# A change to a kernel

A Trainium2 kernel in Tile. Each change is traced through the code before it is run; then its result is given, and at the end why.

## The inputs

From the reference program:

~~~python
D_MODEL = 1024
BATCH = 1
SEQ = 2048
DEPTH = 1
DEC_BATCH = 8
DEC_SEQ = 16
PAST_LEN = 1024
CHUNK = 64
HEAD_DIM = 64
A_HEADS = 6
A_LEFT_CHUNKS = 8
A_REACH = A_LEFT_CHUNKS * CHUNK
REL_CLIP = 128
B_HEADS = 6
B_KV_HEADS = 2
B_GROUP = B_HEADS // B_KV_HEADS
B_WINDOW = 128
B_LEFT_CHUNKS = B_WINDOW // CHUNK
B_REACH = B_LEFT_CHUNKS * CHUNK
M_HEADS = 4
N_MEM = 256
A_W = A_HEADS * HEAD_DIM
B_W = B_HEADS * HEAD_DIM
B_KVW = B_KV_HEADS * HEAD_DIM
M_W = M_HEADS * HEAD_DIM
D_MIX = A_W + B_W + M_W
SPLIT_SIZES = (A_W, A_W, A_W, A_W, B_W, B_KVW, B_KVW, B_W, M_W, M_W)
D_IN = sum(SPLIT_SIZES)
EPS = 1e-6
NEG = -1e30
SCALE = HEAD_DIM ** -0.5
kernel_name = "hybrid_chunk_streaming_encoder_step"
_drawn_inputs = setup_inputs
def setup_inputs(seed: int = 0) -> dict:
    key = jax.random.key(seed)
    ks = jax.random.split(key, 17)
    f32 = jnp.float32
    la = min(A_REACH, PAST_LEN)
    lb = min(B_REACH, PAST_LEN)
    return {
        "x_prompt": jax.random.normal(ks[0], (BATCH, SEQ, D_MODEL), f32),
        "x_sample": jax.random.normal(ks[1], (DEC_BATCH, DEC_SEQ, D_MODEL), f32),
        "cache_a_k": jax.random.normal(ks[2], (DEPTH, DEC_BATCH, la, A_HEADS, HEAD_DIM), f32),
        "cache_a_v": jax.random.normal(ks[3], (DEPTH, DEC_BATCH, la, A_HEADS, HEAD_DIM), f32),
        "cache_b_k": jax.random.normal(ks[4], (DEPTH, DEC_BATCH, lb, B_KV_HEADS, HEAD_DIM), f32),
        "cache_b_v": jax.random.normal(ks[5], (DEPTH, DEC_BATCH, lb, B_KV_HEADS, HEAD_DIM), f32),
        "cache_mem_k": jax.random.normal(ks[6], (DEPTH, DEC_BATCH, N_MEM, M_HEADS, HEAD_DIM), f32),
        "cache_mem_v": jax.random.normal(ks[7], (DEPTH, DEC_BATCH, N_MEM, M_HEADS, HEAD_DIM), f32),
        "mem_prompt": jax.random.normal(ks[8], (BATCH, N_MEM, D_MODEL), f32),
        "g_pre": 1.0 + 0.02 * jax.random.normal(ks[9], (DEPTH, D_MODEL), f32),
        "w_in": jax.random.normal(ks[10], (DEPTH, D_MODEL, D_IN), f32) * D_MODEL ** -0.5,
        "rel_bias_a": 0.1 * jax.random.normal(ks[11], (DEPTH, A_HEADS, 2 * REL_CLIP + 1), f32),
        "sink_b": 0.5 * jax.random.normal(ks[12], (DEPTH, B_HEADS), f32),
        "g_mem": 1.0 + 0.02 * jax.random.normal(ks[13], (DEPTH, D_MODEL), f32),
        "w_mem_kv": jax.random.normal(ks[14], (DEPTH, D_MODEL, 2 * M_W), f32) * D_MODEL ** -0.5,
        "w_out": jax.random.normal(ks[15], (DEPTH, D_MIX, D_MODEL), f32) * D_MIX ** -0.5,
        "g_post": 1.0 + 0.02 * jax.random.normal(ks[16], (DEPTH, D_MODEL), f32),
    }
def setup_inputs(seed=0):
    import zlib
    import numpy as np
    out = dict(_drawn_inputs(seed))
    spreads = {}
    factors = {'rel_bias_a': 3.373, 'sink_b': 6.093, 'g_mem': 2.743, 'g_post': 4.04}
    for name, (base, spread) in spreads.items():
        noise = np.random.default_rng([zlib.crc32(name.encode()), seed]).standard_normal(out[name].shape)
        drawn = base * np.exp(spread * noise) if base else spread * noise
        out[name] = __import__('jax').numpy.asarray(drawn.astype(out[name].dtype))
    for name, factor in factors.items():
        out[name] = (out[name] * factor).astype(out[name].dtype)
    return out
~~~

## The kernel

This version passes the check below. Parts that the changes do not touch are left out, as marked.

~~~python
from contextlib import ExitStack
import numpy as np
import concourse.bass as bass
from concourse import mybir
from concourse._compat import with_exitstack
from concourse.masks import make_identity
F32 = mybir.dt.float32
F32R = mybir.dt.float32r
BF16 = mybir.dt.bfloat16
AF = mybir.ActivationFunctionType
ALU = mybir.AluOpType
AX = mybir.AxisListType
PSUM = bass.MemoryType.PSUM
DRAM = bass.MemoryType.DRAM
D = 1024
KB = D // 128
SEQ = 2048
NG = 4
GR = 512
NB = 8
NS = 16
EPS = 1e-6
BIG = 1e30
SCALE = 0.125
PASSES = ((0, 0), (1, 0), (0, 1))
W_TILES = [("q", 6), ("g", 6), ("q", 7), ("g", 7), ("v", 0, 0), ("v", 0, 1),
# ... lines 27 to 29 left out
LAST, EARLY = 2, 2
ORDERS = ("M0 M1 V0 Pa0 Sa0 Aa0 Pa1 Pb0 Aa1 K0 V1 Sb0 N0 Sa1 Ab0 Pb1 Ab1 Sb1 Pb2 Ab2 Pa2 Sb2 Sa2 Aa2 L0 Q0 Q1 C0",
# ... lines 32 to 34 left out
W_AT = {name: i for i, name in enumerate(W_TILES)}
@with_exitstack
def encoder_step(ctx, tc, x_p, x_s, xT0, xT, mem, memT, wt, wm, g_pre, g_mem, g_post, rel_rev, sink,
                 ckaT, cva, ckbT, cvb, ckmT, cvm, nb_b, nb_bs, mask_new, sel,
                 y_p, y_s, akT, av, bkT, bv, mkT, mv, akTs, avs, bkTs, bvs):
    nc = tc.nc
    pe, act, dve, pool, sp = nc.tensor, nc.scalar, nc.vector, nc.gpsimd, nc.sync
    cst = ctx.enter_context(tc.tile_pool(name="cst", bufs=1))
    wrawp = ctx.enter_context(tc.tile_pool(name="wrawp", bufs=3))
    whlp = ctx.enter_context(tc.tile_pool(name="whlp", bufs=3))
    xp = ctx.enter_context(tc.tile_pool(name="xp", bufs=2))
    nbp = ctx.enter_context(tc.tile_pool(name="nbp", bufs=2))
    sbp = ctx.enter_context(tc.tile_pool(name="sbp", bufs=5))
    cp_ = ctx.enter_context(tc.tile_pool(name="cp", bufs=1))
    bcp = ctx.enter_context(tc.tile_pool(name="bcp", bufs=1))
    stp = ctx.enter_context(tc.tile_pool(name="stp", bufs=4))
    p_mm = ctx.enter_context(tc.tile_pool(name="p_mm", bufs=2, space=PSUM))
    p_s = ctx.enter_context(tc.tile_pool(name="p_s", bufs=1, space=PSUM))
    p_t = ctx.enter_context(tc.tile_pool(name="p_t", bufs=3, space=PSUM))
    p_o = ctx.enter_context(tc.tile_pool(name="p_o", bufs=1, space=PSUM))
    drp = ctx.enter_context(tc.tile_pool(name="drp", bufs=1, space=DRAM))
    xn = cst.tile([128, 10240], F32R, name="xn")
    sh = cst.tile([128, 10496], F32R, name="sh")
    mo = cst.tile([128, 5, KB, 128], F32, name="mo")
    qr = cst.tile([128, 3840], F32R, name="qr")
    gr = cst.tile([128, 1536], F32, name="gr")
    xnT = {0: xn.rearrange("p (a k r) -> p a k r", a=2, k=KB),
           1: xn[:, :8192].rearrange("p (a k r) -> p a k r", a=2, k=KB)}
    qslots = {0: [qr[:, 1920 * i:1920 * i + 1920].rearrange("p (a r) -> p a r", a=3) for i in range(2)],
              1: [t.rearrange("p (a r) -> p a r", a=3) for t in (qr[:, :1536], qr[:, 1536:3072], xn[:, 8192:9728])]}
    gslots = {0: [gr[:, 640 * i:640 * i + 640] for i in range(2)], 1: [gr[:, 512 * i:512 * i + 512] for i in range(3)]}
    mom = mo[:, 4].rearrange("p (f a) b -> p f a b", f=2)
    def region(off, *dims):
        n = int(np.prod(dims))
        ap = sh[:, off:off + n]
        names = "abcde"[:len(dims)]
        if len(dims) > 1:
            pat = " ".join(names)
            ap = ap.rearrange(f"p ({pat}) -> p {pat}", **dict(zip(names[1:], dims[1:])))
        return ap
    keys = region(0, 2, 1664)
    kslot = [keys[:, :, 128 + 512 * i:640 + 512 * i] for i in range(3)]
    pslot = [region(7424 + 1024 * i, 2, 512) for i in range(3)]
    mixhl = region(0, 5, 2, KB, 128)
    memhl = region(0, 2, KB, 256)
    mixlast = xn[:, :8192].rearrange("p (i a k r) -> p i a k r", i=4, a=2, k=KB)
    turn = {"p": 0, "s": 0, "q": 0, "g": 0, "d": 0, "u": 0, "m": 0}
    def vregion(slot):
        return sh[:, 3328 + 1024 * slot:4352 + 1024 * slot].rearrange("p (a b) -> p a b", b=256)
    ident = cst.tile([128, 128], F32, name="ident")
    make_identity(nc, ident)
    ones = cst.tile([128, 128], F32, name="ones")
    dve.memset(ones, 1.0)
    rsn = cst.tile([128, 512], F32, name="rsn")
    expo = cst.tile([128, 8], F32, name="expo")
    act.activation(expo, ones[:, :8], AF.Copy, scale=-0.5)
    gpre = cst.tile([128, KB], F32, name="gpre")
    gmem = cst.tile([128, KB], F32, name="gmem")
    sk = cst.tile([128, 6], F32, name="sk")
    nsk = cst.tile([128, 6], F32, name="nsk")
    sks = cst.tile([128, 3], F32, name="sks")
    nsks = cst.tile([128, 3], F32, name="nsks")
    selt = cst.tile([128, 2], F32, name="selt")
    mK = cst.tile([128, 2, 2, 256], F32R, name="mK")
    mV = cst.tile([128, 2, 2, 256], F32R, name="mV")
    qd = [cst.tile([128, 256], F32, name=f"qd{i}") for i in range(2)]
    skew_d = drp.tile([6, 128 * 768], F32, name="skew_d")
    e_d = drp.tile([6, 768], F32, name="e_d")
    kctx_d = [drp.tile([128, 2, 512], F32, name=f"kctx{i}") for i in range(6)]
    vctx_d = [drp.tile([128, 4, 256], F32, name=f"vctx{i}") for i in range(6)]
    def load_w(src, hl=None):
        raw = wrawp.tile([128, 1024], F32, tag="wraw", name="wraw")
        if hl is None:
            hl = whlp.tile([128, 2, 1024], F32R, tag="whl", name="whl")
        eng = (dve, pool)[turn["s"] % 2 if turn["s"] > 2 else 0]
        for m in [slice(0, 1024)] if turn["s"] else [slice(0, 512), slice(512, 1024)]:
            sp.dma_start(out=raw[:, m], in_=src[:, m])
            act.activation(hl[:, 0, m], raw[:, m], AF.Copy)
            eng.tensor_tensor(hl[:, 1, m], raw[:, m], hl[:, 0, m].bitcast(F32), ALU.subtract)
        turn["s"] += 1
        return hl
    def weights(*name):
        return load_w(wt[W_AT[name]])
    def rms_scale(ss, n, rstd):
        dve.tensor_scalar(rstd[:, :n], ss[:, :n], 1.0 / D, EPS, ALU.mult, ALU.add)
        pool.tensor_tensor(rstd[:, :n], rstd[:, :n], expo[:, :n], ALU.pow)
    def row_scales(rows):
        n = len(rows)
        st = stp.tile([128, 16], F32, tag="nst", name="nst", bufs=3)
        for i, src in enumerate(rows):
            xt = xp.tile([128, D], F32, tag="x", name="xt")
            sp.dma_start(out=xt, in_=src)
            act.activation(xt, xt, AF.Square, accum_out=st[:, i:i + 1])
        rms_scale(st, n, st[:, 8:16])
        return st[:, 8:8 + n]
    def row_factors(rstd, n):
        rb = p_mm.tile([128, 512], F32, tag="mm", name="rb") if n == 4 else p_s.tile([128, 1024], F32, tag="s", name="rb")
        dg = xp.tile([128, 640], F32, tag="xk", name="dg", bufs=2)
        for i in range(n):
            d = dg[:, i * 128:(i + 1) * 128]
            dve.tensor_scalar(d, ident, rstd[:, i:i + 1], None, ALU.mult)
            pe.matmul(rb[:, i * 128:(i + 1) * 128], ones, d, start=True, stop=True)
        return rb
    def scaled(rb, colsrc, gvec, dst, R):
        for k in range(KB):
            xk = colsrc(k)[:, :R]
            dve.scalar_tensor_tensor(xk, xk, gvec[:, k:k + 1], rb[:, :R], ALU.mult, ALU.mult)
            split(dst[:, 0, k, :R], dst[:, 1, k, :R], xk, eng=(dve, pool)[k % 2])
    def loaded(src, R):
        xk = xp.tile([128, 640], F32, tag="xk", name="xk", bufs=2)
        sp.dma_start(out=xk[:, :R], in_=src)
        return xk
    def project_T(w, src, c0, n, ps=None):
        if ps is None:
            ps = p_mm.tile([128, 512], F32, tag="mm", name="psT")
        i = 0
        for k in range(KB):
            for a, b in ((0, 0), (0, 1), (1, 0)):
                pe.matmul(ps[:, :n], w[:, a, k * 128:(k + 1) * 128], src[:, b, k, c0:c0 + n],
                          start=(i == 0), stop=(i == 23))
                i += 1
        return ps
    def project_N(ws, stat, ks=range(KB)):
        ps = p_mm.tile([128, 512], F32, tag="mm", name="psN")
        for k in ks:
            w = ws[k // 4]
            for i, (a, b) in enumerate(PASSES):
                pe.matmul(ps[:, :256], stat(a, k), w[:, b, (k % 4) * 256:(k % 4 + 1) * 256],
                          start=(k == ks[0] and i == 0), stop=(k == ks[-1] and i == 2))
        return ps
    def split(hi, lo, src, scale=None, eng=dve):
        if scale is None:
            act.activation(hi, src, AF.Copy)
            eng.tensor_tensor(lo, src, hi.bitcast(F32), ALU.subtract)
        else:
            act.activation(hi, src, AF.Copy, scale=scale)
            dve.scalar_tensor_tensor(lo, src, scale, hi.bitcast(F32), ALU.mult, ALU.subtract)
    def split_q(q, c, ps):
        for h in range(2):
            m, x = slice(64 * h, 64 * h + 64), slice(64 - 64 * h, 128 - 64 * h)
            act.activation(q[m, h, c], ps[m], AF.Copy, scale=-SCALE)
            dve.scalar_tensor_tensor(q[m, 2, c], ps[m], -SCALE, q[m, h, c].bitcast(F32), ALU.mult, ALU.subtract)
            (act.copy if h else dve.tensor_copy)(q[x, h, c], q[m, h, c].bitcast(F32))
    def split_k(kt, c, ps):
        for h in range(2):
            m, x = slice(64 * h, 64 * h + 64), slice(64 - 64 * h, 128 - 64 * h)
            act.activation(kt[m, h, c], ps[m], AF.Copy)
            dve.tensor_tensor(kt[x, h, c], ps[m], kt[m, h, c].bitcast(F32), ALU.subtract)
    def split_v(slots, i, ps, scale=None):
        for s, v in enumerate(slots):
            src = ps[:, 128 * s:128 * s + 128].rearrange("p (h d) -> p h d", h=2)
            hi = v[:, i, :].rearrange("p (a d) -> p a d", d=64)[:, 0:4:3, :]
            lo = v[:, i, :].rearrange("p (a d) -> p a d", d=64)[:, 1:3, :]
            split(hi, lo, src, scale)
    def scores(out, q, h, qc, segs):
        r = slice(64 * h, 64 * h + 64)
        for c, kt, kc, n in segs:
            pe.matmul(out[:, c:c + n], q[:, h, qc:qc + 128], kt[:, h, kc:kc + n], start=True, stop=False)
            pe.matmul(out[:, c:c + n], q[r, 2, qc:qc + 128], kt[r, h, kc:kc + n], start=False, stop=True)
    def transposed_p(blocks):
        pt = p_t.tile([128, 512], F32, tag="pt", name="pt")
        for i, b in enumerate(blocks):
            pe.transpose(pt[:, i * 128:(i + 1) * 128], b, ident)
        n = 128 * len(blocks)
        dst = pslot[1 + turn["p"] % 2 if turn["m"] else turn["p"] % 3]
        turn["p"] += 1
        split(dst[:, 0, :n], dst[:, 1, :n], pt[:, :n])
        return dst
    def attend(o, items, first):
        n = 2 * len(items)
        i = 0
        for v, pt, c, w, oc in items:
            for part in range(2):
                pe.matmul(o[:, oc:oc + w], v, pt[:, part, c:c + w], start=(first and i == 0), stop=(i == n - 1),
                          skip_group_check=True)
                i += 1
    def merge(o, h, col, dst, n):
        m, x = slice(64 * h, 64 * h + 64), slice(64 - 64 * h, 128 - 64 * h)
        act.activation(dst[m, :n], o[x, col:col + n], AF.Copy)
        dve.tensor_tensor(dst[m, :n], o[m, col:col + n], dst[m, :n], ALU.add)
    def store_T(dst, ps, n, scale=1.0):
        t = sbp.tile([128, 640], F32, tag="sb", name="stgT")
        act.activation(t[:, :n], ps, AF.Copy, scale=scale)
        sp.dma_start(out=dst, in_=t[:, :n])
    def memory_load():
        t = [xp.tile([128, D], F32, tag="x", name="mT") for _ in range(2)]
        for j in range(2):
            sp.dma_start(out=t[j].rearrange("p (k r) -> p k r", r=256), in_=memT[:, 4 * j:4 * j + 4])
        return [t[k // 4][:, (k % 4) * 256:(k % 4 + 1) * 256] for k in range(KB)]
    def memory_rows(cols):
        for k in range(KB):
            act.activation(memhl[:, 0, k], cols[k], AF.Copy, scale=gmem[:, k:k + 1])
            dve.scalar_tensor_tensor(memhl[:, 1, k], cols[k], gmem[:, k:k + 1], memhl[:, 0, k].bitcast(F32),
                                     ALU.mult, ALU.subtract)
        ss = p_o.tile([128, 512], F32, tag="o", name="ssm")
        total = nbp.tile([128, 640], F32, tag="nb", name="sqm")
        for k in range(0, KB, 2):
            t = total if k == 0 else nbp.tile([128, 640], F32, tag="nb", name="sqm1")
            for j in range(2):
                act.activation(t[:, 256 * j:256 * j + 256], cols[k + j], AF.Square)
            if k:
                pool.tensor_tensor(total[:, :512], total[:, :512], t[:, :512], ALU.add)
        for i in range(4):
            pe.matmul(ss[:, 2 * (i % 2):2 * (i % 2) + 2], total[:, i * 128:(i + 1) * 128], ones[:, 0:2],
                      start=(i == 0), stop=(i == 3), skip_group_check=True)
        st = cst.tile([128, 8], F32, name="nstm")
        rms_scale(ss[:, 0:4].rearrange("p (a b) -> p a b", b=2)[:, :, 0], 2, st)
        return st
    def memory_keys(st):
        rk = sbp.tile([128, 640], F32, tag="sb", name="rk")[:, :256]
        act.activation(rk, row_factors(st, 2)[:, :256], AF.Copy)
        for p in range(2):
            w = load_w(wm[p])
            ps = project_T(w, memhl, 0, 256)
            t = sbp.tile([128, 640], F32, tag="sb", name="mkn")[:, :256]
            dve.tensor_tensor(t, ps[:, :256], rk, ALU.mult)
            split_k(mK[:, p], slice(0, 256), t)
            sp.dma_start(out=mkT[p], in_=t)
        ws = [load_w(wm[2]), load_w(wm[3])]
# ... lines 254 to 257 left out
    def toeplitz(h, n, c0, c1):
        return skew_d[h, 127:127 + 767 * 128].rearrange("(p c) -> p c", c=767)[:n, c0:c1]
    def biases():
        sp.dma_start(out=sk, in_=sink.partition_broadcast(128))
        sp.dma_start(out=selt, in_=sel)
        dve.tensor_scalar(nsk, sk, -1.0, None, ALU.mult)
        for j in range(3):
            dve.tensor_scalar(sks[:, j:j + 1], selt[:, 0:1], sk[:, j:j + 1], None, ALU.mult)
            dve.scalar_tensor_tensor(sks[:, j:j + 1], selt[:, 1:2], sk[:, 3 + j:4 + j], sks[:, j:j + 1],
                                     ALU.mult, ALU.add)
        dve.tensor_scalar(nsks, sks, -1.0, None, ALU.mult)
        er = nbp.tile([128, 640], F32, tag="nb", name="er")
        sp.dma_start(out=er[0:6, 0:257], in_=rel_rev)
        ee = gr[:, 768:1536]
        dve.memset(ee[0:6, 0:768], 0.0)
        dve.tensor_scalar(er[0:6, 0:257], er[0:6, 0:257], -1.0, None, ALU.mult)
        dve.tensor_scalar(ee[0:6, 0:511], ee[0:6, 0:511], er[0:6, 0:1], None, ALU.add)
        dve.tensor_copy(ee[0:6, 511:767], er[0:6, 0:256])
        sp.dma_start(out=e_d, in_=ee[0:6, 0:768])
    def bands():
        for h in range(6):
            sp.dma_start(out=skew_d[h].rearrange("(p c) -> p c", c=768), in_=e_d[h].partition_broadcast(128))
    def sample_attn(f, Q, G, kts, vts, ncach, new, bias, skcol):
# ... lines 281 to 283 left out
        o = p_o.tile([128, 512], F32, tag="o", name="so")
        for hf in range(2):
            qh = Q[:, 128 * hf:128 * hf + 128]
            s = p_s.tile([128, 1024], F32, tag="s", name="ss")
            for b in range(4):
                pe.matmul(s[32 * b:32 * b + 32, o0:o0 + ncach], qh[:, 32 * b:32 * b + 32], kts(hf, b),
                          start=True, stop=True, skip_group_check=True)
            if new:
                pe.matmul(s[:, 512:576], qh, new[0][:, 64 * hf:64 * hf + 64], start=True, stop=True)
            st = stp.tile([128, 16], F32, tag="st", name="sst")
            sb = sbp.tile([128, 640], F32, tag="sb", name="ssb")
            if bias is not None:
                dve.tensor_tensor_reduce(sb[:, :nk], s[:, o0:o0 + nk], bias[:, :nk], 1.0,
                                         3.0e38 if skcol is None else nsks[:, skcol:skcol + 1],
                                         ALU.add, ALU.min, st[:, 0:1])
                act.activation(sb[:, :nk], sb[:, :nk], AF.Exp, bias=st[:, 0:1], scale=-1.0, accum_out=st[:, 1:2])
            else:
                dve.tensor_reduce(st[:, 0:1], s[:, :nk], AX.X, ALU.min)
                act.activation(sb[:, :nk], s[:, :nk], AF.Exp, bias=st[:, 0:1], scale=-1.0, accum_out=st[:, 1:2])
            if skcol is not None:
# ... lines 304 to 306 left out
            pT = sbp.tile([128, 640], F32, tag="sb", name="spT")
            oh = o[:, 128 * hf:128 * hf + 128]
            if new:
                rr = slice(64 * hf, 64 * hf + 64)
                pt = p_t.tile([128, 512], F32, tag="pt", name="spt")
                pe.transpose(pt[:64, :128], sb[:, ncach:ncach + 64], ident)
                act.activation(pT[rr, 512:640], pt[:64, :128], AF.Copy)
            pt = p_t.tile([128, 512], F32, tag="pt", name="spt")
            for t in range(nt):
                pe.transpose(pt[:, t * 128:(t + 1) * 128], sb[:, t * 128:(t + 1) * 128], ident)
            act.activation(pT[:, :nt * 128], pt[:, :nt * 128], AF.Copy)
            if new:
                pe.matmul(oh, pT[rr, 512:640], new[1][rr], start=True, stop=False, skip_group_check=True)
            for t in range(nt):
                for b in range(4):
                    c = t * 128 + 32 * b
                    pe.matmul(oh[32 * b:32 * b + 32], pT[:, c:c + 32], vts(hf, b, t), start=(t == 0 and not new),
                              stop=(t == nt - 1), skip_group_check=True)
            on = sb[:, :128]
            dve.tensor_scalar(on, oh, st[:, 3:4], 0.5, ALU.mult, ALU.mult)
            pt = p_t.tile([128, 512], F32, tag="pt", name="spt")
            pe.transpose(pt[:, :128], on, ident)
            for h in range(2):
                r, c0 = slice(64 * h, 64 * h + 64), 64 * hf
                dve.tensor_tensor(mo[r, 4, f, c0:c0 + 64].rearrange("p (e s) -> p e s", s=16),
                                  pt[r, :128].rearrange("p (e c s) -> p e c s", c=2, s=16)[:, :, h],
                                  G[r, 512 + c0:576 + c0].rearrange("p (e s) -> p e s", s=16), ALU.mult)
    def spare_load(i, src):
        t = mo[:, 0:4, 3 * i:3 * i + 2]
        sp.dma_start(out=t, in_=src.rearrange("p (b a k) -> p b a k", b=4, a=2))
        return t.rearrange("p b a k -> p b (a k)")
    def sample_m(pr, Q, G):
        kth, vt = [], []
        for hf in range(2):
            kth.append(spare_load(hf, ckmT[pr, hf]))
            t = xp.tile([128, D], F32, tag="x", name="vtm")
            sp.dma_start(out=t, in_=cvm[pr, hf])
            vt.append(t.rearrange("p (b t d) -> p b t d", b=4, t=2))
        sample_attn(6 + pr, Q, G, lambda hf, b: kth[hf][:, b], lambda hf, b, t: vt[hf][:, b, t],
                    256, None, None, None)
    def group_rows(g):
        return [x_p[g * GR + i * 128:g * GR + (i + 1) * 128] for i in range(4)] + ([x_s] if g == 0 else [])
    def next_scales(g):
        rb = row_factors(row_scales(group_rows(g)), 4)
        act.activation(rsn, rb, AF.Copy)
    def load_rows(g):
        t = {}
        def column(k):
            if g == 1 or k in (0, 1):
                return loaded(xT[g - 1, :, k], 512)
            if k % 2 == 0:
                t[0] = xp.tile([128, D], F32, tag="x", name="xk2")
                sp.dma_start(out=t[0].rearrange("p (k r) -> p k r", k=2), in_=xT[g - 1, :, k:k + 2])
            return t[0][:, 512 * (k % 2):512 * (k % 2) + 512]
        scaled(rsn, column, gpre, xnT[1], 512)
    def first_rows():
        xm = mo.rearrange("p a b c -> p (a b c)").rearrange("p (k r) -> p k r", k=KB)
        sums = [xp.tile([128, 640], F32, tag="xk", name="sq", bufs=2) for _ in range(2)]
        wg = None
        for k in range(KB):
            sp.dma_start(out=xm[:, k], in_=xT0[:, k])
            if k == 0:
                sp.dma_start(out=gpre, in_=g_pre)
                wq = weights("q", 6)
            if k == 3:
                wg = weights("g", 6)
            act.activation(xnT[0][:, 0, k], xm[:, k], AF.Copy, scale=gpre[:, k:k + 1])
            dve.scalar_tensor_tensor(xnT[0][:, 1, k], xm[:, k], gpre[:, k:k + 1], xnT[0][:, 0, k].bitcast(F32),
                                     ALU.mult, ALU.subtract)
        for k in range(KB):
            total = sums[k % 2]
            t = total if k < 2 else nbp.tile([128, 640], F32, tag="nb", name="sq1")
            if k in (0, 1, 2):
                pool.tensor_tensor(t, xm[:, k], xm[:, k], ALU.mult)
            else:
                act.activation(t, xm[:, k], AF.Square)
            if k > 1:
                (pool if k < 6 else dve).tensor_tensor(total, total, t, ALU.add)
        return xm, sums, wq, wg
    def first_scales(xm, sums):
        ss = p_o.tile([128, 512], F32, tag="o", name="ss")
        for j, t in enumerate(sums):
            for i in range(5):
                pe.matmul(ss[:, 2 * i:2 * i + 2], t[:, i * 128:(i + 1) * 128], ones[:, 0:2],
                          start=(j == 0 and i == 0), stop=(j == 1 and i == 4), skip_group_check=True)
        st = cst.tile([128, 8], F32, name="nst0")
        rms_scale(ss[:, 0:10].rearrange("p (a b) -> p a b", b=2)[:, :, 0], 5, st)
        rb = row_factors(st, 5)
        rs = mo[:, :, 2]
        act.activation(rs, rb[:, :640].rearrange("p (a b) -> p a b", b=128), AF.Copy)
        return rs, st
    def gains():
        t = xp.tile([128, D], F32, tag="x", name="gpost")
        sp.dma_start(out=t, in_=g_post.partition_broadcast(128))
        return t, stp.tile([128, 32], F32, tag="pst", name="pst", bufs=2)
    def project_out(ws, c, i, gpost, st):
        ps = project_N(ws, lambda a, k: mixhl[:, i, a, k])
        junk = cp_.tile([128, 128], F32, tag="ksm", name="junk", bufs=2).bitcast(BF16)
        act.activation(junk, ps[:, :256], AF.Square, accum_out=st[:, 4 * i + c:4 * i + c + 1])
        dve.tensor_tensor(mo[:, i, 2 * c:2 * c + 2].rearrange("p a b -> p (a b)"), ps[:, :256],
                          gpost[:, 256 * c:256 * c + 256], ALU.mult)
    def finish(g, tiles, st):
        rows = group_rows(g)
        for i in tiles:
            o = mo[:, i].rearrange("p a b -> p (a b)")
            r = stp.tile([128, 4], F32, tag="fin", name="fin")
            dve.tensor_reduce(r[:, 0:1], st[:, 4 * i:4 * i + 4], AX.X, ALU.add)
            rms_scale(r[:, 0:1], 1, r[:, 1:2])
            xt = xp.tile([128, D], F32, tag="x", name="xr")
            sp.dma_start(out=xt, in_=rows[i])
            act.activation(o, o, AF.Copy, scale=r[:, 1:2])
            pool.tensor_tensor(o, o, xt, ALU.add)
            sp.dma_start(out=y_s if i == 4 else y_p[g * GR + i * 128:g * GR + (i + 1) * 128], in_=o)
    def halves(g):
        return ((0, 384), (384, 256)) if g == 0 else ((0, 512),)
    def xg(g):
        return xnT[min(g, 1)]
    def columns(w, g, n0, n):
        early = g == 0 and n0 and turn["u"] < 4
        ps = p_t.tile([128, 512], F32, tag="pt", name="psT0") if early else None
        ps = project_T(w, xg(g), n0, n, ps)[:, :n]
        if g:
            return ps
        turn["u"] += 1
        if turn["u"] > 4:
            t = xp.tile([128, 640], F32, tag="xk", name="cs", bufs=2)[:, :n]
        else:
            t = sbp.tile([128, 640], F32, tag="sb", name="cs")[:, :n]
        if turn["u"] < 7:
            act.activation(t, ps, AF.Copy)
            ps = t
        dve.tensor_tensor(t.rearrange("p (a b) -> p a b", b=128), ps.rearrange("p (a b) -> p a b", b=128),
                          rs[:, n0 // 128:(n0 + n) // 128], ALU.mult)
        return t
    def block_q(g, p, w=None):
        w = w or weights("q", p)
        slots = qslots[min(g, 1)]
        q = slots[turn["q"] % len(slots)]
        turn["q"] += 1
        for c0, n in halves(g):
            ps = columns(w, g, c0, n)
            m = min(512, c0 + n) - c0
            if m < n:
                d = qd[turn["d"] % 2]
                turn["d"] += 1
                for h in range(2):
                    r = slice(64 * h, 64 * h + 64)
                    act.activation(d[r].rearrange("p (e c s) -> p e c s", c=2, s=16)[:, :, h],
                                   ps[r, m:n].rearrange("p (e s) -> p e s", s=16), AF.Copy, scale=-SCALE)
            split_q(q, slice(c0, c0 + m), ps[:, :m])
        return (q, d) if g == 0 else (q, None)
    def block_g(g, p, w=None):
        w = w or weights("g", p)
        slots = gslots[min(g, 1)]
        G = slots[turn["g"] % len(slots)]
        turn["g"] += 1
        for c0, n in halves(g):
            ps = columns(w, g, c0, n)
            act.activation(G[:, c0:c0 + n], ps[:, :n], AF.Tanh, scale=0.5)
            dve.scalar_tensor_tensor(G[:, c0:c0 + n], G[:, c0:c0 + n], 1.0, ps[:, :n], ALU.add, ALU.mult)
        return G
    for t in qd:
        pool.memset(t, 0.0)
    xm, sums, wq, wg = first_rows()
    biases()
    rs, rs_rows = first_scales(xm, sums)
    qg = [(*block_q(0, 6, wq), block_g(0, 6, wg))]
    w7 = [weights("q", 7), weights("g", 7)]
    sp.dma_start(out=gmem, in_=g_mem)
    mT = memory_load()
    mst = memory_rows(mT)
    qg.append((*block_q(0, 7, w7[0]), block_g(0, 7, w7[1])))
    memory_keys(mst)
    for p in range(2):
        sample_m(p, *qg[p][1:])
    bands()
    bctx = None
    for g in range(NG):
        def block_k(p, dst, outT, outTs, lastn):
            w = weights("k", p)
            for c0, n in halves(g):
                ps = columns(w, g, c0, n)
                m = min(512, c0 + n) - c0
                split_k(dst, slice(c0, c0 + m), ps[:, :m])
                if m < n:
                    ksm = cp_.tile([128, 128], F32, tag="ksm", name="ksm", bufs=2)
# ... lines 493 to 497 left out
        def block_v(slots, half):
            ws = [weights("v", half, r) for r in range(2)]
            for i in range(5 if g == 0 else 4):
                ps = project_N(ws, lambda a, k: xg(g)[:, a, k, i * 128:(i + 1) * 128])
                if i == 4:
# ... lines 503 to 509 left out
                    return [vsm[:, 0:128], vsm[:, 128:256]]
                split_v(slots, i, ps, rs_rows[:, i:i + 1] if g == 0 else None)
                if g == NG - 1:
                    t = xp.tile([128, 640], F32, tag="xk", name="stgN", bufs=2)
# ... lines 514 to 522 left out
        def gate(f, col, n, sums, G, g=g):
            dst = mom[:, f - 6, col // 128:(col + n) // 128] if f > 5 and g else mo[:, col // 128:(col + n) // 128, f]
            pool.tensor_tensor(dst, sums[:, :n].rearrange("p (a b) -> p a b", b=128),
                               G[:, col:col + n].rearrange("p (a b) -> p a b", b=128), ALU.mult)
        def attn_m(g, pr, q, Q, G):
            f = 6 + pr
            sums = cp_.tile([128, 512], F32, tag="sums", name="sums")
            for h in range(2):
                s = p_s.tile([128, 1024], F32, tag="s", name="sm")
                st = stp.tile([128, 16], F32, tag="st", name="stm")
                for i in range(4):
                    scores(s, q, h, i * 128, [(i * 256, mK[:, pr], 0, 256)])
                dve.tensor_reduce(st[:, 0:4], s.rearrange("p (a b) -> p a b", b=256), AX.X, ALU.min)
                sbs = []
                for i2 in range(2):
                    sb = sbp.tile([128, 640], F32, tag="sb", name="sbm")
# ... lines 539 to 542 left out
                    for i in (2 * i2, 2 * i2 + 1):
                        c = sb[:, (i % 2) * 256:(i % 2) * 256 + 256]
                        dve.tensor_scalar(c, c, st[:, 8 + i:9 + i], 0.5, ALU.mult, ALU.mult)
                    sbs.append(sb)
                o = p_o.tile([128, 512], F32, tag="o", name="om")
# ... lines 548 to 554 left out
        def project_a(pr, kcur, vcur):
            ksm = block_k(pr, kcur, akT[pr], akTs[pr], 512)
            if g < NG - 1:
                sp.dma_start(out=kctx_d[3 * (g % 2) + pr], in_=kcur.bitcast(F32))
                sp.dma_start(out=vctx_d[3 * (g % 2) + pr], in_=vcur.bitcast(F32))
            return ksm, *block_q(g, pr), block_g(g, pr)
        def sample_a(pr, Q, G, ksm, vsm):
            bias = nbp.tile([128, 640], F32, tag="nb", name="nbs")
            sp.dma_start(out=bias[:, 512:576], in_=mask_new)
            for h in range(2):
                for b in range(4):
                    r = 32 * b + 16 * h
                    sp.dma_start(out=bias[r:r + 16, 0:512], in_=toeplitz(2 * pr + h, 16, 0, 512))
                    sp.dma_start(out=bias[r:r + 16, 512 + 16 * b:528 + 16 * b],
                                 in_=toeplitz(2 * pr + h, 16, 512, 528))
            kt, vt = {}, {}
            def kts(hf, b):
                if b % 2 == 0:
                    if pr == 0 or (pr == 1 and b == 2):
                        kt[0] = spare_load(b // 2, ckaT[pr, 2 * hf + b // 2])
                        kt[0] = kt[0].rearrange("p (b c) k -> p b c k", b=2)
                    else:
                        t = wrawp.tile([128, 1024], F32, tag="wraw", name="kta")
                        sp.dma_start(out=t, in_=ckaT[pr, 2 * hf + b // 2])
                        kt[0] = t.rearrange("p (b k) -> p b k", b=2)
                return kt[0][:, b % 2]
            def vts(hf, b, t):
                if b % 2 == 0 and t == 0:
                    v = xp.tile([128, D], F32, tag="x", name="vta")
                    sp.dma_start(out=v, in_=cva[pr, 2 * hf + b // 2])
                    vt[b // 2] = v.rearrange("p (b t d) -> p b t d", b=2, t=4)
                return vt[b // 2][:, b % 2, t]
            sample_attn(pr, Q, G, kts, vts, 512, (ksm, vsm), bias, None)
        def attn_a(pr, q, G, slot, vcur, vctx=None):
            nb = []
            for h in range(2):
                t = nbp.tile([128, 640], F32, tag="nb", name="nbA")
                sp.dma_start(out=t, in_=toeplitz(2 * pr + h, 128, 0, 640))
                pool.memset(t[0:64, 576:640], BIG)
                pool.memset(t[64:128, 0:64], BIG)
                nb.append(t)
            for i0 in (0, 2):
                sbs, sts = {}, []
                for i in (i0, i0 + 1):
# ... lines 599 to 604 left out
                    for h in range(2):
                        s = p_s.tile([128, 1024], F32, tag="s", name="sa")
                        scores(s, q, h, i * 128, segs)
                        if i == i0:
                            sts.append(stp.tile([128, 16], F32, tag="st", name="sta"))
                        st = sts[h]
                        e = i - i0
                        sb = sbp.tile([128, 640], F32, tag="sb", name="sba")
                        dve.tensor_tensor_reduce(sb[:, :nk], s[:, c0:c0 + nk], nb[h][:, 640 - nk:], 1.0,
                                                 3.0e38, ALU.add, ALU.min, st[:, e:e + 1])
                        act.activation(sb[:, :nk], sb[:, :nk], AF.Exp, bias=st[:, e:e + 1], scale=-1.0,
                                       accum_out=st[:, 2 + e:3 + e])
                        dve.reciprocal(st[:, 4 + e:5 + e], st[:, 2 + e:3 + e])
                        dve.tensor_scalar(sb[:, :nk], sb[:, :nk], st[:, 4 + e:5 + e], 0.5, ALU.mult, ALU.mult)
                        sbs[h, i] = sb
                o = p_o.tile([128, 512], F32, tag="o", name="oa")
                for h in range(2):
# ... lines 622 to 627 left out
                    while k < len(ent):
                        part, width = [], 0
                        while k < len(ent) and width + len(ent[k][1]) <= 4:
                            part.append(ent[k])
                            width += len(ent[k][1])
                            k += 1
# ... lines 634 to 643 left out
                sums = cp_.tile([128, 512], F32, tag="sums", name="sums")
# ... lines 645 to 647 left out
        def project_b(j0):
            return *block_q(g, 3 + j0), block_g(g, 3 + j0)
        def sample_b(j0, Q, G, ksm, vsm):
            bias = nbp.tile([128, 640], F32, tag="nb", name="nbsb")
            sp.dma_start(out=bias[:, 0:192], in_=nb_bs[j0])
            kb = wrawp.tile([128, 1024], F32, tag="wraw", name="ktb")
            sp.dma_start(out=kb, in_=ckbT)
            vb = xp.tile([128, D], F32, tag="x", name="vtb")
            sp.dma_start(out=vb, in_=cvb)
            sample_attn(3 + j0, Q, G, lambda hf, b: kb[:, (4 * hf + b) * 128:(4 * hf + b) * 128 + 128],
                        lambda hf, b, t: vb[:, (4 * hf + b) * 128:(4 * hf + b) * 128 + 128],
                        128, (ksm, vsm), bias, j0)
        def attn_b(j0, q, G, vcur, ctxt):
            nb = nbp.tile([128, 640], F32, tag="nb", name="nbB")
# ... lines 662 to 664 left out
            sums = cp_.tile([128, 512], F32, tag="sums", name="sums")
            for h in range(2):
                hh = j0 + 3 * h
                s = p_s.tile([128, 1024], F32, tag="s", name="sb_")
                st = stp.tile([128, 16], F32, tag="st", name="stb")
# ... lines 670 to 674 left out
                for i in range(4):
                    a = 0 if i or g else 128
                    if i % 2 == 0:
                        sb = sbp.tile([128, 640], F32, tag="sb", name="sbb")
# ... lines 679 to 692 left out
                o = p_o.tile([128, 512], F32, tag="o", name="ob")
# ... lines 694 to 718 left out
        def load_ctx(pr):
            if g:
                pool.dma_start(out=kslot[at[pr] - 1], in_=kctx_d[3 * ((g - 1) % 2) + pr])
                pool.dma_start(out=vc[pr], in_=vctx_d[3 * ((g - 1) % 2) + pr])
        def keep_context():
            k, v = (bcp.tile([128, *n], F32R, tag=t, name=t) for t, n in (("bk", (2, 128)), ("bv", (256,))))
            dve.tensor_copy(k, ks[3][:, :, 384:512].bitcast(F32))
            dve.tensor_copy(v, v3[:, 3].bitcast(F32))
            return k, v
# ... lines 728 to 765 left out
        def split_mixed(dst, i, fs, src):
            dve.tensor_copy(dst[:, i, 0, fs], src)
            pool.tensor_tensor(dst[:, i, 1, fs], src, dst[:, i, 0, fs].bitcast(F32), ALU.subtract)
        if g < NG - 1:
            nrt = 5 if g == 0 else 4
            for i in range(nrt):
                if g == 0:
                    split_mixed(mixhl, i, slice(0, KB), mo[:, i])
                else:
                    split_mixed(mixhl, i, slice(0, 6), mo[:, i, :6])
                    split_mixed(mixhl, i, slice(6, KB), mom[:, :, i])
            if g:
                turn["m"] = 1
# ... lines 779 to 787 left out
        for i in range(4):
            split_mixed(mixlast, i, slice(0, LAST), mo[:, i, :LAST])
            split_mixed(mixlast, i, slice(LAST + 1, 6), mo[:, i, LAST + 1:6])
            split_mixed(mixlast, i, slice(6, KB), mom[:, :, i])
        early = [k for k in range(KB) if k != LAST]
        spare = rsn.rearrange("p (i r) -> p i r", i=4)
        for c in range(EARLY):
            ws = [weights("o", c, r) for r in range(2)]
            for i in range(4):
                ps = project_N(ws, lambda a, k: mixlast[:, i, a, k], early)
                for f in (2 * c, 2 * c + 1):
                    act.activation(spare[:, i] if f == LAST else mo[:, i, f], ps[:, 128 * (f % 2):128 * (f % 2) + 128], AF.Copy)
        room = [t.rearrange("p (a b) -> p a b", a=2) for t in (sh[:, 5376:7424], xn[:, 8192:])]
        wl = weights("last")
        ws = [load_w(wt[W_AT["o", EARLY + j // 2, j % 2]], (room + [None] * 2)[j]) for j in range(4)]
        gpost, st = gains()
        for i in range(4):
            split_mixed(mixlast, i, LAST, mo[:, i, LAST])
            xt = xp.tile([128, D], F32, tag="x", name="xr") if i % 2 else wrawp.tile([128, D], F32, tag="wraw", name="xr")
            sp.dma_start(out=xt, in_=group_rows(g)[i])
            o = mo[:, i].rearrange("p a b -> p (a b)")
            ps = p_t.tile([128, 512], F32, tag="pt", name="psL")
            for j, (a, b) in enumerate(PASSES):
                pe.matmul(ps, mixlast[:, i, a, LAST], wl[:, b, :512], start=(j == 0), stop=(j == 2))
            for f0, f1 in ((0, 2), (2, 3), (3, 4)):
                part = spare[:, i] if f0 == LAST else o[:, 128 * f0:128 * f1]
                dve.tensor_tensor(o[:, 128 * f0:128 * f1], ps[:, 128 * f0:128 * f1], part, ALU.add)
            junk = sbp.tile([128, 640], F32, tag="sb", name="sqo")
            act.activation(junk[:, :512], o[:, :512], AF.Square, accum_out=st[:, 4 * i:4 * i + 1])
            dve.tensor_tensor(o[:, :512], o[:, :512], gpost[:, :512], ALU.mult)
            r = stp.tile([128, 4], F32, tag="fin", name="fin")
            for c in range(EARLY, 4):
                ps = project_N(ws[2 * (c - EARLY):][:2], lambda a, k: mixlast[:, i, a, k])
                m = slice(256 * c, 256 * c + 256)
                junk = cp_.tile([128, 128], F32, tag="ksm", name="junk", bufs=2).bitcast(BF16)
                act.activation(junk, ps[:, :256], AF.Square, accum_out=st[:, 4 * i + c:4 * i + c + 1])
                dve.tensor_tensor(o[:, m], ps[:, :256], gpost[:, m], ALU.mult)
                if c < 3:
                    dve.tensor_tensor(r[:, 0:1], st[:, 4 * i:4 * i + 1], st[:, 4 * i + 2:4 * i + 3], ALU.add)
                    dve.tensor_scalar(r[:, 0:1], r[:, 0:1], 1.0 / D, EPS, ALU.mult, ALU.add)
            dve.scalar_tensor_tensor(r[:, 0:1], st[:, 4 * i + 3:4 * i + 4], 1.0 / D, r[:, 0:1], ALU.mult, ALU.add)
            pool.tensor_tensor(r[:, 1:2], r[:, 0:1], expo[:, 0:1], ALU.pow)
            for c in range(2):
                m = slice(512 * c, 512 * c + 512)
                dve.scalar_tensor_tensor(o[:, m], o[:, m], r[:, 1:2], xt[:, m], ALU.mult, ALU.add)
                sp.dma_start(out=y_p[g * GR + i * 128:g * GR + (i + 1) * 128, m], in_=o[:, m])
def _pairs_b(a, axis):
    return np.take(a, [0, 3, 1, 4, 2, 5], axis=axis)
# ... lines 836 to 839 left out
    def cols(x):
        return c(x.T.reshape(KB, 128, -1).transpose(1, 0, 2))
# ... lines 842 to 844 left out
    def blockT(m):
        return m.reshape(KB, 128, 128).transpose(1, 0, 2).reshape(128, 1024)
    def blocksN(m):
        return [m[512 * i:512 * i + 512].reshape(4, 128, 256).transpose(1, 0, 2).reshape(128, 1024) for i in range(2)]
    def column(kind, p):
        if p < 3:
            o = {"q": 0, "k": 384, "g": 1152}[kind] + 128 * p
            return w[:, o:o + 128]
        if p < 6:
            if kind == "k":
                return w[:, 1920:2048]
            return (qb if kind == "q" else gb)[:, 128 * (p - 3):128 * (p - 2)]
        o = {"q": 2560, "g": 2816}[kind] + 128 * (p - 6)
        return w[:, o:o + 128]
# ... lines 859 to 875 left out
    kb = cache_b_k[0].reshape(8, 128, 128)
# ... lines 877 to 903 left out
        rel_rev=rel_bias_a[0, :, ::-1], sink=sink_b.reshape(6),
        ckaT=ka.transpose(3, 0, 4, 1, 2).reshape(3, 4, 128, 1024),
        cva=va.transpose(4, 0, 3, 1, 2, 5).reshape(3, 4, 128, 1024),
        ckbT=kb.transpose(2, 0, 1).reshape(128, 1024), cvb=vb.transpose(1, 0, 2).reshape(128, 1024),
        ckmT=km.transpose(3, 0, 4, 1, 2).reshape(2, 2, 128, 1024),
        cvm=vm.transpose(4, 0, 3, 1, 2, 5).reshape(2, 2, 128, 1024),
        nb_b=nb_b, nb_bs=nb_bs.reshape(3, 128, 192), mask_new=mask_new.reshape(128, 64), sel=sel.reshape(128, 2))
_OUTS = {"y_p": (SEQ, D), "y_s": (128, D), "akT": (3, 128, 512), "av": (512, 384), "bkT": (128, 128), "bv": (128, 128),
         "mkT": (2, 128, 256), "mv": (256, 256), "akTs": (3, 128, 128), "avs": (128, 384), "bkTs": (128, 128),
         "bvs": (128, 128)}
def kernel(**inputs):
    import concourse.bacc as bacc
    import concourse.tile as tile
    from concourse.bass_utils import run_bass_kernel_spmd
    laid = _layout(**{k: np.asarray(v) for k, v in inputs.items()})
    nc = bacc.Bacc("TRN2", target_bir_lowering=False, num_devices=1)
    arrays, args = {}, {}
    for name, a in laid.items():
        a = np.ascontiguousarray(a)
        arrays["in_" + name] = a
        args[name] = nc.dram_tensor("in_" + name, a.shape, mybir.dt.from_np(a.dtype), kind="ExternalInput").ap()
    for name, shape in _OUTS.items():
        args[name] = nc.dram_tensor("out_" + name, shape, F32, kind="ExternalOutput").ap()
    with tile.TileContext(nc, schedule_with_timeline_sim=True) as tc:
        encoder_step(tc, **args)
    res = run_bass_kernel_spmd(nc, [arrays], core_ids=[0]).results[0]
    o = {name: np.asarray(res["out_" + name]) for name in _OUTS}
    def keys(a, *shape):
        return np.ascontiguousarray(np.moveaxis(a.reshape(-1, 64, a.shape[-1]), 2, 0)).reshape(shape)
    return (o["y_p"].reshape(1, SEQ, D), o["y_s"].reshape(8, 16, D),
            keys(o["akT"], 1, 1, 512, 6, 64), o["av"].reshape(1, 1, 512, 6, 64),
# ... lines 935 to 939 left out
~~~

## The check

Each version is built for the chip and then run in the instruction-level simulator with its race detector on. The run must end, and the outputs must be finite and agree with the reference within bounds. A version can fail by a data race, a semaphore race, a deadlock, NaN or inf, wrong values, a read of memory that it has not written, or a refusal by the build. The simulator fills memory that was never written with NaN and refuses most reads of bytes that still belong to an earlier tile. Tile gives a tile its slot at its first write; tiles of one tag take their slots in the order in which the code first writes them, while other ready work may be reordered; a deadlock over slots is found when the kernel is built.

## Change 1, to the kernel above

~~~diff
--- before.py
+++ after.py
@@ -56,12 +56,11 @@
     xn = cst.tile([128, 10240], F32R, name="xn")
     sh = cst.tile([128, 10496], F32R, name="sh")
     mo = cst.tile([128, 5, KB, 128], F32, name="mo")
-    qr = cst.tile([128, 3840], F32R, name="qr")
+    qr = cst.tile([128, 4096], F32R, name="qr")
     gr = cst.tile([128, 1536], F32, name="gr")
     xnT = {0: xn.rearrange("p (a k r) -> p a k r", a=2, k=KB),
            1: xn[:, :8192].rearrange("p (a k r) -> p a k r", a=2, k=KB)}
-    qslots = {0: [qr[:, 1920 * i:1920 * i + 1920].rearrange("p (a r) -> p a r", a=3) for i in range(2)],
-              1: [t.rearrange("p (a r) -> p a r", a=3) for t in (qr[:, :1536], qr[:, 1536:3072], xn[:, 8192:9728])]}
+    qslots = [t.rearrange("p (a r) -> p a r", a=4) for t in (qr[:, :2048], qr[:, 2048:], xn[:, 8192:])]
     gslots = {0: [gr[:, 640 * i:640 * i + 640] for i in range(2)], 1: [gr[:, 512 * i:512 * i + 512] for i in range(3)]}
     mom = mo[:, 4].rearrange("p (f a) b -> p f a b", f=2)
     def region(off, *dims):
@@ -173,7 +172,7 @@
         for h in range(2):
             m, x = slice(64 * h, 64 * h + 64), slice(64 - 64 * h, 128 - 64 * h)
             act.activation(q[m, h, c], ps[m], AF.Copy, scale=-SCALE)
-            dve.scalar_tensor_tensor(q[m, 2, c], ps[m], -SCALE, q[m, h, c].bitcast(F32), ALU.mult, ALU.subtract)
+            dve.scalar_tensor_tensor(q[m, 2 + h, c], ps[m], -SCALE, q[m, h, c].bitcast(F32), ALU.mult, ALU.subtract)
             (act.copy if h else dve.tensor_copy)(q[x, h, c], q[m, h, c].bitcast(F32))
     def split_k(kt, c, ps):
         for h in range(2):
@@ -187,10 +186,9 @@
             lo = v[:, i, :].rearrange("p (a d) -> p a d", d=64)[:, 1:3, :]
             split(hi, lo, src, scale)
     def scores(out, q, h, qc, segs):
-        r = slice(64 * h, 64 * h + 64)
         for c, kt, kc, n in segs:
-            pe.matmul(out[:, c:c + n], q[:, h, qc:qc + 128], kt[:, h, kc:kc + n], start=True, stop=False)
-            pe.matmul(out[:, c:c + n], q[r, 2, qc:qc + 128], kt[r, h, kc:kc + n], start=False, stop=True)
+            for part in (h, 2 + h):
+                pe.matmul(out[:, c:c + n], q[:, part, qc:qc + 128], kt[:, h, kc:kc + n], start=part == h, stop=part != h)
     def transposed_p(blocks):
         pt = p_t.tile([128, 512], F32, tag="pt", name="pt")
         for i, b in enumerate(blocks):
@@ -349,7 +347,12 @@
     def next_scales(g):
         rb = row_factors(row_scales(group_rows(g)), 4)
         act.activation(rsn, rb, AF.Copy)
+    def zero_rows(q):
+        for h in range(2):
+            pool.memset(q[64 - 64 * h:128 - 64 * h, 2 + h].bitcast(F32), 0.0)
     def load_rows(g):
+        if g == 1:
+            zero_rows(qslots[2])
         t = {}
         def column(k):
             if g == 1 or k in (0, 1):
@@ -440,7 +443,7 @@
         return t
     def block_q(g, p, w=None):
         w = w or weights("q", p)
-        slots = qslots[min(g, 1)]
+        slots = qslots if g else qslots[:2]
         q = slots[turn["q"] % len(slots)]
         turn["q"] += 1
         for c0, n in halves(g):
@@ -467,6 +470,8 @@
         return G
     for t in qd:
         pool.memset(t, 0.0)
+    for q in qslots[:2]:
+        zero_rows(q)
     xm, sums, wq, wg = first_rows()
     biases()
     rs, rs_rows = first_scales(xm, sums)
@@ -916,7 +921,7 @@
     import concourse.tile as tile
     from concourse.bass_utils import run_bass_kernel_spmd
     laid = _layout(**{k: np.asarray(v) for k, v in inputs.items()})
-    nc = bacc.Bacc("TRN2", target_bir_lowering=False, num_devices=1)
+    nc = bacc.Bacc("TRN2", target_bir_lowering=False, num_devices=1, dynamic_dma_scratch_size=4096)
     arrays, args = {}, {}
     for name, a in laid.items():
         a = np.ascontiguousarray(a)
~~~

### Trace

1. The hunks in order.
- `qr` grows from 3840 to 4096 columns. `qslots` becomes one list of three views, each four planes of 512: `qr[:, :2048]`, `qr[:, 2048:]` and `xn[:, 8192:]`.
- `split_q` writes its low part to plane `2 + h` instead of the shared plane 2.
- `scores` runs two 128-row matmuls, on planes `h` and `2 + h`, where the second had 64 rows.
- `zero_rows` is new. It has Pool memset the other half of planes 2 and 3. It is called in `load_rows` for `qslots[2]` when `g == 1`, and at the start for `qslots[:2]`.
- `block_q` picks two slots for group 0 and three afterwards.
- `Bacc` receives `dynamic_dma_scratch_size=4096`.

2. Shapes. Does group 0 still fit? Its slots had planes of 640 columns and now have 512. `halves(0)` gives (0, 384) and (384, 256). In `block_q`, `m = min(512, c0 + n) - c0` is 384, then 128, so `split_q` gets columns 0:384 and 384:512. Columns 512:640 go to `qd`, not to the slot. For g ≥ 1 the only half is (0, 512). The largest column is 511, so the plane width closes this. `xn[:, 8192:]` is 10240 − 8192 = 2048 columns, which divides by four.

3. Arithmetic of `scores`. For h = 0, `split_q` writes the high part to rows 0:64 of plane 0, copies it to rows 64:128, and writes the low part to rows 0:64 of plane 2. `split_k` puts the high key in rows 0:64 of `kt[:, 0]` and the low key in rows 64:128.
The first matmul gives q_hi·k_hi + q_hi·k_lo. The second gives q_lo·k_hi plus rows 64:128 of plane 2 times k_lo, which must be zero.
`zero_rows` at h = 0 clears `q[64:128, 2]`, and at h = 1 `q[0:64, 3]`. For h = 1 the low part is in rows 64:128 of plane 3. The zero rows are exactly the complement. The keys in those rows are already read by the first matmul, so no unwritten key is newly touched. `start=part == h, stop=part != h` makes plane h first and plane 2 + h last: one group per segment, in the same columns as before.

4. Who writes the zeros before the first read? For slots 0 and 1, `zero_rows` runs before `first_rows()` and so before the first `block_q(0, 6, wq)`. For slot 2, `block_q` in group 0 uses `qslots[:2]`, so slot 2 is not taken while `xnT[0]` fills all 10240 columns of `xn`.
From group 1 it is taken: `turn["q"]` is 2 after the two memory blocks, then 8 after three A and three B blocks of group 0, and 8 % 3 = 2, so the first block of group 1 probably uses slot 2. Whatever the exact count, a group 1 projection needs `xnT[1]`, whose group 1 rows only `load_rows(1)` writes, and `zero_rows(qslots[2])` is its first statement. The zeros precede the first use in program order.

5. Does that memset destroy group 0 data? Columns 8192:10240 are the tail of the low half of `xnT[0]`. The call site of `load_rows` is left out. But the same function overwrites `xn[:, :8192]` through `scaled(rsn, column, gpre, xnT[1], 512)`, and every group 0 projection reads all k of both halves. Any such projection after it would already see group 1 rows. So program order has all group 0 reads before `load_rows(1)`. Tile adds the write-after-read wait from TensorE to Pool. The range 8192:10240 does not meet `xnT[1]`.

6. Are the zeros preserved? `split_q` writes `q[m, h]`, `q[x, h]` and `q[m, 2 + h]`, so the rows `q[x, 2 + h]` are never rewritten. The two slots in `qr` have no other printed user, and group 0 and later groups now share the same layout, so changing group does not move the planes; the old split at 1920 against 1536 would have broken this.
Slot 2 lies above `mixlast` and `xnT[1]`, both of which end at 8192. `room` takes `xn[:, 8192:]` for weights, but after the last group's first `split_mixed` calls in program order, when no more scores follow. The zeros hold through groups 1 to 3.

7. Slot lifetimes. Is a q slot reused too early? The counts are two, then three, as before, so rotation is unchanged. Slot reuse within `qr` is ordered by Tile from overlapping accesses. No pool tag gains or loses a tile, so no slot wait is added.

8. Space, because the limit is near. Bytes per partition: `xn` 40960, `sh` 41984, `mo` 20480, `qr` 16384, `gr` 6144, `ident` and `ones` 1024, `rsn` 2048, `mK` and `mV` 8192, `qd` 2048, small constants about 320: 139584. Weights raw 12288 and split 24576: 176448. `x` 8192, `xk` 5120, `nb` 5120, `sb` 12800: 207680. `sums` and `ksm` 3072, `bk` and `bv` 2048, statistics about 832: 213632.
The Trainium skill's SBUF page gives 224 KiB active less a 16 KiB descriptor scratch, 212992 bytes. The old 212608 fitted with 384 to spare; the new total exceeds it by 640. With a 4096-byte scratch the bound becomes 229376 − 4096 = 225280, so 11648 bytes remain. Some tiles of left-out lines may be missing, but the old sum had to fit with them.

9. Is the smaller scratch enough for Pool's DMAs? `load_ctx` issues `kslot` with two 2 KiB runs for each of 128 partitions and `vc` with 4 KiB rows. The first is 256 runs over 16 engines: 16 data descriptors each plus a completion. The Trainium skill's DMA page gives 16 bytes per descriptor and rings over 16 partitions for each side. At 17 × 16 = 272 bytes per engine and side, 4096 bytes hold several such transfers. How full the ring may become before issue waits is something the Trainium skill does not say; nothing printed exceeds it by one DMA. DMAs from `sp` do not use the ring.

10. Operand legality of `pool.memset(q[...].bitcast(F32), 0.0)`. It targets SBUF, partition starts 64 and 0, 512 contiguous 4-byte elements: legal for GpSimd. One question remains: other writes to F32R tiles are typed F32R, for example `dve.tensor_copy(k, ...)` and the casting `pool.dma_start`, whereas this one writes as F32 and TensorE then reads it as F32R. Zero is exact in either form, so values are right. Whether the builder insists that every producer of an F32R operand be typed so is not stated by the Trainium skill, so this is a remaining risk rather than a finding.

11. Neighbours. The matmuls in `scores` now both use all 128 rows, so no row-tile change occurs inside a group, and PSUM targets are unchanged. `split_q` keeps its engines and takes at most one PSUM operand per VectorE instruction. Memsets in the prologue sit beside `pool.memset(t, 0.0)` on disjoint tiles. Attention code left out may index q directly; the printed reads all go through `scores`.

12. Weighing. No ordering, value or space fault appeared. The riskiest new access is TensorE reading the zero half of slot 2 in `xn`, closed by `if g == 1: zero_rows(qslots[2])` preceding the rows of group 1. The residual doubt is a builder rule on F32R producers, then ring capacity. The forecast is that the version passes.

Verdict before the run: it passes the check (chance of passing: 66 in 100).

### Result

The version passed the check. It also gave the right result on a Trainium2 chip.

## Why change 1 passed

A near version was refused by the build:

~~~text
ValueError: Not enough space for pool "stp" with 0.8125 kb per partition, max_allocated=0 in MemoryType.SB. There was 0.03125 kb per partition left
  Pool allocated at kernel.py:50
  line 933, in kernel: encoder_step(tc, **args)
~~~

From that version to this one:

~~~diff
--- before.py
+++ after.py
@@ -922,5 +922,5 @@
     from concourse.bass_utils import run_bass_kernel_spmd
     laid = _layout(**{k: np.asarray(v) for k, v in inputs.items()})
-    nc = bacc.Bacc("TRN2", target_bir_lowering=False, num_devices=1)
+    nc = bacc.Bacc("TRN2", target_bir_lowering=False, num_devices=1, dynamic_dma_scratch_size=4096)
     arrays, args = {}, {}
     for name, a in laid.items():
~~~

The version was most likely to break on SBUF space. `qr` grows from 3840 to 4096 columns of 4 bytes, which is 1024 bytes more per partition.

The near version differs only in the `bacc.Bacc(...)` line, which there has no `dynamic_dma_scratch_size=4096`. Its message says that pool "stp", the last SBUF pool created, needs 0.8125 kb (832 bytes) while 0.03125 kb (32 bytes) was left: 800 bytes short. Less the growth of 1024, the starting kernel had 224 bytes to spare, and that protected it.

The Trainium skill's SBUF page gives the descriptor scratch as 16 KiB. Reducing it to 4096 frees 12288 bytes and leaves 11488 after "stp". That a pool must fit in the bytes left comes from the message. That the scratch counts against those bytes comes from the two versions, which differ in that argument alone. The 16 KiB comes from that page.

The values hold because `pool.memset(q[64 - 64 * h:128 - 64 * h, 2 + h].bitcast(F32), 0.0)` clears exactly the rows that `split_q` leaves unwritten in planes 2 and 3. The full-height second matmul in `scores` therefore adds only q_lo·k_hi. For the slot in `xn`, the call under `if g == 1` precedes the `xnT[1]` writes on which every group 1 projection depends.

The trace in hindsight. Step 8 decided it: the growth does not fit beside the default scratch and fits beside 4096 bytes. Its totals are false in three places. "384 to spare" is 224, "exceeds it by 640" is 800, and "11648 bytes remain" is 11488. Its sum follows from the printed tiles, so 160 bytes against the 212992 limit are not accounted for by printed lines; the step did allow for missing tiles.

The result settles the doubts of steps 9 and 10: the smaller ring served these DMAs in the simulator and on the chip, and the build accepted zeros written as F32 and read as F32R. Steps 4, 5 and 11 rested partly on left-out call sites and attention code.

To carry over. When a persistent SBUF tile grows in a nearly full kernel, add the pools in bytes against the limit left by the DMA scratch. If the scratch is cut to make room, check the descriptors of the Pool-issued DMAs too.
